# Ordering the second layer's attention start behind the residual save, and marker semaphores around the softmax steps of DVE and Pool

A Trainium2 kernel in raw Bass, reviewed for correctness before it was run.

## The reference

~~~python
import math
import jax, jax.numpy as jnp
from jax import lax
import numpy as np
D_MODEL = 1024
BATCH = 1
SEQ = 1024
DEPTH = 2
HEAD_DIM = 64
N_HEADS_A = 8
N_HEADS_B = 8
W_A = N_HEADS_A * HEAD_DIM
W_B = N_HEADS_B * HEAD_DIM
DILATED_PAIRS = ((128, 1), (512, 4), (2048, 16))
DSW_BLOCK = 64
GRID_W = 64
NA_ROWS = 8
NA_COLS = 16
NA_COL_BLOCK = 16
NA_COL_REGION = NA_COL_BLOCK + NA_COLS
N_HEADS_C = D_MODEL // (2 * HEAD_DIM)
DIFF_BLOCK = 128
D_FF = -(-8 * D_MODEL // (3 * 256)) * 256
RMS_EPS = 1e-6
SUBLN_EPS = 1e-5
kernel_name = "hybrid_dilated_natten_diffattn_encoder"
def rmsnorm(x, g, eps=RMS_EPS):
    xf = x.astype(jnp.float32)
    y = xf * lax.rsqrt(jnp.mean(xf * xf, axis=-1, keepdims=True) + eps)
    return (y * g.astype(jnp.float32)).astype(x.dtype)
def alibi_slopes(n):
    return jnp.exp2(-8.0 * jnp.arange(1, n + 1, dtype=jnp.float32) / n)
def lambda_init_fn(layer):
    return 0.8 - 0.6 * math.exp(-0.3 * layer)
def swiglu(h, w_gate, w_up, w_down):
    return (jax.nn.silu(h @ w_gate) * (h @ w_up)) @ w_down
def dilated_window_branch(q, k, v, slopes, window, dilation):
    B, H, T, Dh = q.shape
    half = window // (2 * dilation)
    L = T // dilation
    nb = -(-L // DSW_BLOCK)
    Lq = nb * DSW_BLOCK
    K = DSW_BLOCK + 2 * half
    def strided(a):
        return a.reshape(B, H, L, dilation, Dh).transpose(0, 1, 3, 2, 4)
    qs = jnp.pad(strided(q), ((0, 0), (0, 0), (0, 0), (0, Lq - L), (0, 0)))
    kpad = ((0, 0), (0, 0), (0, 0), (half, Lq - L + half), (0, 0))
    ks = jnp.pad(strided(k), kpad)
    vs = jnp.pad(strided(v), kpad)
    key_idx = np.arange(nb)[:, None] * DSW_BLOCK + np.arange(K)[None, :]
    kb = ks[:, :, :, key_idx, :]
    vb = vs[:, :, :, key_idx, :]
    qb = qs.reshape(B, H, dilation, nb, DSW_BLOCK, Dh)
    off = np.arange(K)[None, :] - half - np.arange(DSW_BLOCK)[:, None]
    key_j = key_idx - half
    valid = ((np.abs(off)[None] <= half)
             & (key_j[:, None, :] >= 0) & (key_j[:, None, :] < L))
    s = jnp.einsum('bhrnqd,bhrnkd->bhrnqk', qb, kb) * (HEAD_DIM ** -0.5)
    dist = (np.abs(off) * dilation).astype(np.float32)
    s = s - (slopes[:, None, None] * dist[None])[None, :, None, None]
    s = jnp.where(valid[None, None, None], s, -jnp.inf)
    m = jnp.max(s, axis=-1, keepdims=True)
    p = jnp.exp(s - m)
    l = jnp.sum(p, axis=-1, keepdims=True)
    o = jnp.einsum('bhrnqk,bhrnkd->bhrnqd', p, vb) / l
    lse = (m + jnp.log(l))[..., 0]
    o = o.reshape(B, H, dilation, Lq, Dh)[:, :, :, :L].transpose(0, 1, 3, 2, 4).reshape(B, H, T, Dh)
    lse = lse.reshape(B, H, dilation, Lq)[..., :L].transpose(0, 1, 3, 2).reshape(B, H, T)
    return o, lse
def dilated_mixture_attention(q, k, v):
    H = q.shape[1]
    slopes = alibi_slopes(H)
    outs, lses = [], []
    for window, dilation in DILATED_PAIRS:
        o, lse = dilated_window_branch(q, k, v, slopes, window, dilation)
        outs.append(o)
        lses.append(lse)
    wts = jax.nn.softmax(jnp.stack(lses, axis=0), axis=0)
    y = wts[0][..., None] * outs[0]
    for i in range(1, len(outs)):
        y = y + wts[i][..., None] * outs[i]
    return y
def neighborhood_attention(q, k, v, rpb):
    B, H, T, Dh = q.shape
    rows = T // GRID_W
    kh = min(NA_ROWS, rows)
    n_cb = GRID_W // NA_COL_BLOCK
    qg = q.reshape(B, H, rows, GRID_W, Dh)
    kg = k.reshape(B, H, rows, GRID_W, Dh)
    vg = v.reshape(B, H, rows, GRID_W, Dh)
    cb_start = np.clip(np.arange(n_cb) * NA_COL_BLOCK - NA_COLS // 2, 0, GRID_W - NA_COL_REGION)
    key_cols = cb_start[:, None] + np.arange(NA_COL_REGION)[None, :]
    q_cols = np.arange(GRID_W).reshape(n_cb, NA_COL_BLOCK)
    wc = np.clip(q_cols - NA_COLS // 2, 0, GRID_W - NA_COLS)[..., None]
    kc = key_cols[:, None, :]
    col_valid = (kc >= wc) & (kc < wc + NA_COLS)
    col_bias_idx = np.clip(kc - q_cols[..., None] + NA_COLS - 1, 0, 2 * NA_COLS - 2)
    scale = HEAD_DIM ** -0.5
    def row_step(r):
        rs = jnp.clip(r - kh // 2, 0, rows - kh)
        k_rows = lax.dynamic_slice_in_dim(kg, rs, kh, axis=2)
        v_rows = lax.dynamic_slice_in_dim(vg, rs, kh, axis=2)
        q_row = lax.dynamic_index_in_dim(qg, r, axis=2, keepdims=False)
        k_blk = k_rows[:, :, :, key_cols, :]
        v_blk = v_rows[:, :, :, key_cols, :]
        q_blk = q_row.reshape(B, H, n_cb, NA_COL_BLOCK, Dh)
        s = jnp.einsum('bhcqd,bhrckd->bhcqrk', q_blk, k_blk) * scale
        row_idx = (rs + jnp.arange(kh) - r + NA_ROWS - 1)[None, None, :, None]
        bias = rpb[:, row_idx, col_bias_idx[:, :, None, :]]
        s = s + bias[None].astype(jnp.float32)
        s = jnp.where(col_valid[:, :, None, :], s, -jnp.inf)
        p = jax.nn.softmax(s.reshape(B, H, n_cb, NA_COL_BLOCK, kh * NA_COL_REGION), axis=-1)
        p = p.reshape(s.shape)
        o = jnp.einsum('bhcqrk,bhrckd->bhcqd', p, v_blk)
        return o.reshape(B, H, GRID_W, Dh)
    out = lax.map(row_step, jnp.arange(rows))
    return out.transpose(1, 2, 0, 3, 4).reshape(B, H, T, Dh)
def differential_attention(q, k, v, lam):
    B, H, _, T, Dh = q.shape
    slopes = alibi_slopes(H)
    nq = T // DIFF_BLOCK
    q_blocks = q.reshape(B, H, 2, nq, DIFF_BLOCK, Dh).transpose(3, 0, 1, 2, 4, 5)
    kpos = jnp.arange(T)
    scale = Dh ** -0.5
    def block(args):
        qb, start = args
        s = jnp.einsum('bhiqd,bhikd->bhiqk', qb, k) * scale
        qpos = start + jnp.arange(DIFF_BLOCK)
        dist = jnp.abs(qpos[:, None] - kpos[None, :]).astype(jnp.float32)
        s = s - (slopes[:, None, None] * dist[None])[None, :, None]
        p = jax.nn.softmax(s, axis=-1)
        a = p[:, :, 0] - lam * p[:, :, 1]
        return jnp.einsum('bhqk,bhkd->bhqd', a, v)
    out = lax.map(block, (q_blocks, jnp.arange(nq) * DIFF_BLOCK))
    return out.transpose(1, 2, 0, 3, 4).reshape(B, H, T, 2 * Dh)
def even_mixer(h, w_in, w_out, rpb):
    B, T, _ = h.shape
    proj = (h @ w_in).astype(jnp.float32)
    cuts = np.cumsum([W_A, W_A, W_A, W_B, W_B])
    qa, ka, va, qb, kb, vb = jnp.split(proj, cuts, axis=-1)
    def heads(a):
        return a.reshape(B, T, -1, HEAD_DIM).transpose(0, 2, 1, 3)
    ya = dilated_mixture_attention(heads(qa), heads(ka), heads(va))
    yb = neighborhood_attention(heads(qb), heads(kb), heads(vb), rpb)
    y = jnp.concatenate([ya, yb], axis=1).transpose(0, 2, 1, 3).reshape(B, T, W_A + W_B)
    return y.astype(h.dtype) @ w_out
def odd_mixer(h, w_qkv, w_out, lam_q1, lam_k1, lam_q2, lam_k2, subln, layer):
    B, T, _ = h.shape
    proj = (h @ w_qkv).astype(jnp.float32)
    q, k, v = jnp.split(proj, 3, axis=-1)
    q = q.reshape(B, T, N_HEADS_C, 2, HEAD_DIM).transpose(0, 2, 3, 1, 4)
    k = k.reshape(B, T, N_HEADS_C, 2, HEAD_DIM).transpose(0, 2, 3, 1, 4)
    v = v.reshape(B, T, N_HEADS_C, 2 * HEAD_DIM).transpose(0, 2, 1, 3)
    lam_init = lambda_init_fn(layer)
    f32 = jnp.float32
    lam = (jnp.exp(jnp.sum(lam_q1.astype(f32) * lam_k1.astype(f32)))
           - jnp.exp(jnp.sum(lam_q2.astype(f32) * lam_k2.astype(f32))) + lam_init)
    y = differential_attention(q, k, v, lam)
    y = rmsnorm(y, subln, SUBLN_EPS) * (1.0 - lam_init)
    y = y.transpose(0, 2, 1, 3).reshape(B, T, N_HEADS_C * 2 * HEAD_DIM)
    return y.astype(h.dtype) @ w_out
def setup_inputs(seed: int = 0) -> dict:
    key = jax.random.key(seed)
    ks = jax.random.split(key, 24)
    f32 = jnp.float32
    def w(k, shape, fan_in):
        return jax.random.normal(k, shape, f32) * fan_in ** -0.5
    def gain(k, n):
        return 1.0 + 0.02 * jax.random.normal(k, (n,), f32)
    D = D_MODEL
    WC = N_HEADS_C * 2 * HEAD_DIM
    return {
        "x": jax.random.normal(ks[0], (BATCH, SEQ, D), f32),
        "a0_norm": gain(ks[1], D),
        "a0_w_in": w(ks[2], (D, 3 * W_A + 3 * W_B), D),
        "a0_w_out": w(ks[3], (W_A + W_B, D), W_A + W_B),
        "a0_rpb": 0.1 * jax.random.normal(ks[4], (N_HEADS_B, 2 * NA_ROWS - 1, 2 * NA_COLS - 1), f32),
        "f0_norm": gain(ks[5], D),
        "f0_w_gate": w(ks[6], (D, D_FF), D),
        "f0_w_up": w(ks[7], (D, D_FF), D),
        "f0_w_down": w(ks[8], (D_FF, D), D_FF),
        "a1_norm": gain(ks[9], D),
        "a1_w_qkv": w(ks[10], (D, 3 * WC), D),
        "a1_w_out": w(ks[11], (WC, D), WC),
        "a1_lam_q1": 0.1 * jax.random.normal(ks[12], (HEAD_DIM,), f32),
        "a1_lam_k1": 0.1 * jax.random.normal(ks[13], (HEAD_DIM,), f32),
        "a1_lam_q2": 0.1 * jax.random.normal(ks[14], (HEAD_DIM,), f32),
        "a1_lam_k2": 0.1 * jax.random.normal(ks[15], (HEAD_DIM,), f32),
        "a1_subln": gain(ks[16], 2 * HEAD_DIM),
        "f1_norm": gain(ks[17], D),
        "f1_w_gate": w(ks[18], (D, D_FF), D),
        "f1_w_up": w(ks[19], (D, D_FF), D),
        "f1_w_down": w(ks[20], (D_FF, D), D_FF),
        "final_norm": gain(ks[21], D),
    }
def reference(x, a0_norm, a0_w_in, a0_w_out, a0_rpb, f0_norm, f0_w_gate, f0_w_up, f0_w_down,
              a1_norm, a1_w_qkv, a1_w_out, a1_lam_q1, a1_lam_k1, a1_lam_q2, a1_lam_k2, a1_subln,
              f1_norm, f1_w_gate, f1_w_up, f1_w_down, final_norm):
    ffn_params = [(f0_norm, f0_w_gate, f0_w_up, f0_w_down),
                  (f1_norm, f1_w_gate, f1_w_up, f1_w_down)]
    for layer in range(DEPTH):
        if layer % 2 == 0:
            x = x + even_mixer(rmsnorm(x, a0_norm), a0_w_in, a0_w_out, a0_rpb)
        else:
            x = x + odd_mixer(rmsnorm(x, a1_norm), a1_w_qkv, a1_w_out,
                              a1_lam_q1, a1_lam_k1, a1_lam_q2, a1_lam_k2, a1_subln, layer)
        g, wg, wu, wd = ffn_params[layer]
        x = x + swiglu(rmsnorm(x, g), wg, wu, wd)
    return rmsnorm(x, final_norm)
_drawn_inputs = setup_inputs
def setup_inputs(seed=0):
    import zlib
    import numpy as np
    out = dict(_drawn_inputs(seed))
    spreads = {}
    factors = {'a0_norm': 5.161,
     'a0_rpb': 4.173,
     'f0_norm': 2.894,
     'a1_norm': 3.099,
     'a1_lam_q2': 200.0,
     'a1_subln': 26.054,
     'f1_norm': 14.59,
     'final_norm': 20.719}
    for name, (base, spread) in spreads.items():
        noise = np.random.default_rng([zlib.crc32(name.encode()), seed]).standard_normal(out[name].shape)
        drawn = base * np.exp(spread * noise) if base else spread * noise
        out[name] = __import__('jax').numpy.asarray(drawn.astype(out[name].dtype))
    for name, factor in factors.items():
        out[name] = (out[name] * factor).astype(out[name].dtype)
    return out
~~~

## The kernel before

This version failed with a data race:

~~~text
RaceCondition: Single-core race (core 0)
WRITE(XY_61) without proper synchronization with prior op READ(X_70) that updates x_saved to 16, but this WRITE only waited on x_saved >= 0. The prior op is SDMA packets on HWDGE queue of SP (qSPDynamicHW) engines 0,1,2,3,4,5,6,7,8,9,10,11,12,13,14,15 (#205 on engine 0).
Prior Instruction I-427 :  SP DMACopy wait:S[d_free]>=356 out=[dt.float32@x_scratch_set:[[8192, 128], [1, 8192]]] in=[dt.float32@X_70_set:[[8192, 128], [1, 8192]]] queue=qSPDynamicHW mode=Copy oob_is_err=True cce_op=AluOpType.bypass single_packet=False ant_dge_precooked=True  update:S[x_saved]+=16
Current Instruction I-5621 : DVE Memset out=[dt.float32@XY_61_set+256:[[512, 128], [1, 256]]] mode=Const constant=0  update:S[xy_zero]++1
~~~

Parts that the change does not touch are left out, as marked.

~~~python
import math
import numpy as np
import concourse.bass as bass
from concourse import mybir
D = 1024
T = 1024
KC = D // 128
DH = 64
F = 2816
FT = F // 128
NP = 8
NQ = T // 128
RMS_EPS = 1e-6
SUBLN_EPS = 1e-5
LAM_INIT = 0.8 - 0.6 * math.exp(-0.3)
GRID, ROWS, COLS = 64, 8, 16
BIG = 1e30
BIAS_W = T + (NQ - 1) * 128
EDGE_ROWS, MID_ROWS = 14, 10
TAB_B = (EDGE_ROWS + MID_ROWS) * GRID
PROJ = 3 * NP
W_ATTN = [0, PROJ + KC + 2 * FT]
W_OUT = [w + PROJ for w in W_ATTN]
W_FFN = [w + KC for w in W_OUT]
N_STRIPS = 2 * (PROJ + KC + 2 * FT)
# ... lines 26 to 37 left out
    return (first + 6) * GRID
def build(nc, x_in, wstrips, wdown, gains, subln, lams, ali_a, ali_c, tab_b, out):
    f32, f32r = mybir.dt.float32, mybir.dt.float32r
    ALU, ACT = mybir.AluOpType, mybir.ActivationFunctionType
    place = [-(-nc.sbuf_base // 64) * 64]
    def sb(name, shape, dt=f32):
        size = int(np.prod(shape[1:])) * 4
        t = nc.alloc_sbuf_tensor_at(name, shape, dt, offset=place[0])
        place[0] += -(-size // 32) * 32
        return t
    HH = sb("HH", [128, KC, T], f32r)
    HL = sb("HL", [128, KC, T], f32r)
    RSTD = sb("RSTD", [128, T])
    WS = sb("WS", [128, 2, 2, 1024], f32r)
    WR = sb("WR", [128, 2, 512])
    IDENT = sb("IDENT", [128, 128])
    ONES = sb("ONES", [128, 128])
    GAIN = sb("GAIN", [128, 5, KC])
    SUBG = sb("SUBG", [128, 2])
    NEGLAM = sb("NEGLAM", [128, 4])
    EPS = sb("EPS", [128, 2])
    ST = sb("ST", [128, 2, 8])
    region = place[0]
    XY = sb("XY", [128, 4, 128], f32r)
    KS = sb("KS", [128, 2, 2, T], f32r)
    QR = sb("QR", [128, 2, T])
    VS = sb("VS", [128, 2, NQ, 256], f32r)
    BIAS = sb("BIAS", [128, 2, 2, BIAS_W])
    AT = sb("AT", [128, 2, NQ, 2, 256], f32r)
    E0 = sb("E0", [128, T])
    E1 = sb("E1", [128, 2, T])
    YS = sb("YS", [128, 2, 256])
    assert place[0] <= nc.sbuf_usable_end
    place[0] = region
    X = sb("X", [128, KC, T])
    SQ = sb("SQ", [128, 2, T])
    ACC = sb("ACC", [128, T])
    shared = place[0]
    LV = sb("LV", [128, 4, DH])
    LP = sb("LP", [128, 2, DH])
    place[0] = shared
    YL = sb("YL", [128, 2, T])
    YH = sb("YH", [128, KC, T], f32r)
    YO = sb("YO", [128, KC, T], f32r)
    assert place[0] <= nc.sbuf_usable_end
    place[0] = shared
    DR = sb("DR", [128, 1024])
    DS = sb("DS", [128, 2, 1024], f32r)
    SIL = sb("SIL", [128, T])
    UT = sb("UT", [128, T])
    PROD = sb("PROD", [128, T])
    AH = sb("AH", [128, T], f32r)
    AL = sb("AL", [128, T], f32r)
    y_dram = nc.dram_tensor("y_scratch", [KC, 128, T], f32, kind="Internal").ap()
    x_dram = nc.dram_tensor("x_scratch", [128, KC, T], f32, kind="Internal").ap()
    PS = nc.alloc_psum_tensor("PS", [128, 8, 512], f32)
    S_BANK, T_BANK, PV_BANK, FILL_BANK = (0, 2), 4, 6, 7
    G_BANK, U_BANK, D_BANK, SSQ_BANK = 0, 2, 4, 4
    def banks(a, n, w=512):
        return PS[:, a:a + n, 0:w].rearrange("p a b -> p (a b)")
    def f(ap):
        return ap.bitcast(f32)
    S = {}
    for name in ("ones_ready ident_ready gains_full consts_ready lam_ready acc_zero "
                 "raw_full0 raw_full1 w_hi w_lo "
                 "x_full0 x_full1 x_full2 x_full3 x_saved "
                 "sq_done xhi_done xlo_done sadd ssq_done sqrt_done rstd_done "
                 "fill_done fill_evac kmul_done khi_done tv_done vhi_done vlo_done "
                 "xy_act xy_dve bias_full0 bias_full1 bneg_done qk_done ttr_done exp_done rec_done "
                 "p0_ready p1_ready c1_ready escaled t_done hi_done lo_done pv_done y_copy y_done "
                 "y_out0 y_out1 yl_full0 yl_full1 yhi_done ylo_done ysq_done yssq_done ysqrt_done yrec_done ynorm_done "
                 "op_done op_free g_done u_done gmul_done sil_done umul_done prod_done ahi_done alo_done "
                 "d_full d_hi d_lo d_done d_free xy_zero out_ready out_full").split():
        S[name] = nc.alloc_semaphore(name)
    def unit(P, n, m, kind):
        return 8 * P + 2 * (n // 2) + m if kind != "C" else 64 + 4 * (P - 8) + n // 2
    def t_count(P, n, m, kind):
        return 16 * P + 2 * n + m + 1 if kind != "C" else 128 + 8 * (P - 8) + n + 1
    def iterations(eng, body, head, layer):
        if layer == 0:
            with eng.Fori(0, 2) as i:
                head(2 * i, 0, "A")
                body(2 * i, 0, "A", "A", True)
                body(2 * i + 1, 1, "A", "AB", False)
            head(4, 0, "B")
            for P in range(4, 8):
                body(P, P % 2, "B", "B" if P < 7 else None, P < 7)
        else:
            head(8, 0, "C")
            with eng.Fori(0, 3) as i:
                for par in range(2):
                    body(8 + 2 * i + par, par, "C", "C", True)
            body(14, 0, "C", "C", True)
            body(15, 1, "C", None, False)
    FILLS = [(0, 0, 24), (1, 0, 24), (2, 0, 24), (3, 0, 12), (3, 12, 24), (4, 0, 24), (5, 0, 12), (5, 12, 24)]
    EVAC_AT = {1: 0, 2: 1, 3: 2, 5: 3, 6: 4}
    TV_AT = {2: 0, 4: 1}
    SPLIT_AT = {0: 4, 3: 5, 6: 6}
    def w_base(P):
        return 3 * P if not isinstance(P, int) or P < 8 else W_ATTN[1] + 3 * (P - 8)
    def strip_of(P, layer):
        return 3 * P if layer == 0 else 3 * P + (W_ATTN[1] - 24)
    def sync_program(e):
        def raw(w):
            for x in range(2):
                if not (isinstance(w, int) and w == 0):
                    e.wait_ge(S["w_lo"], 2 * w + x - 1)
                e.dma_start(WR[:, x, :], wstrips[w, x]).then_inc(S[f"raw_full{x}"], 16)
        def load_x(src):
            for c in range(4):
                e.dma_start(X[:, 2 * c:2 * c + 2, :], src[:, 2 * c:2 * c + 2, :]).then_inc(S[f"x_full{c}"], 16)
        def bias(P, par, kind):
            e.wait_ge(S["ttr_done"], 16 * (P - 1) if not isinstance(P, int) or P else 0)
            if kind == "C":
                e.dma_start(BIAS[:, par, 0, :], ali_c[P - 8]).then_inc(S[f"bias_full{par}"], 16)
            else:
                src, w = (ali_a, BIAS_W) if kind == "A" else (tab_b, TAB_B)
                pair = P if kind == "A" else P - 4
                e.dma_start(BIAS[:, par, :, 0:w], src[pair]).then_inc(S[f"bias_full{par}"], 16)
        def attention(layer):
            P0 = 8 * layer
            kind = "AC"[layer]
            w0 = strip_of(P0, layer)
            raw(w0 + 2)
            e.wait_ge(S["rstd_done"], 2 * layer + 1)
            bias(P0, 0, kind)
            raw(w0 + 3)
            raw(w0 + 4)
            def body(P, par, kind, nxt, looks):
                if nxt is None:
                    return
                w = strip_of(P, layer)
                raw(w + 5)
                if nxt != "AB":
                    bias(P + 1, 1 - par, nxt)
                raw(w + 6)
                raw(w + 7)
            if layer == 0:
                with e.Fori(0, 2) as i:
                    for par in range(2):
                        P = 2 * i + par
                        w = strip_of(P, layer)
                        raw(w + 5)
                        e.wait_ge(S["ttr_done"], 16 * P)
                        e.dma_start(BIAS[:, 1 - par, :, :], ali_a[P + 1]).then_inc(S[f"bias_full{1 - par}"], 16)
                        raw(w + 6)
                        raw(w + 7)
                for P in range(4, 8):
                    body(P, P % 2, "B", "B" if P < 7 else None, True)
            else:
                iterations(e, body, lambda *a: None, 1)
        def out_projection(o):
            last = 8 * o + 7
            kind = "BC"[o]
            e.wait_ge(S["y_out0"], 16 * (32 if o == 0 else 48))
            e.wait_ge(S["y_out1"], 16 * (32 if o == 0 else 48))
            for k in range(KC):
                if k >= 2:
                    e.wait_ge(S["ylo_done"], 8 * o + k - 1)
                e.dma_start(YL[:, k % 2, :], y_dram[k]).then_inc(S[f"yl_full{k % 2}"], 16)
                if k == 1:
                    load_x(x_in if o == 0 else x_dram)
            with e.Fori(0, KC // 2) as i:
                for b in range(2):
                    raw(W_OUT[o] + 2 * i + b + 2)
        def ffn(n):
            e.wait_ge(S["op_done"], 16 * (n + 1))
            def body(t, last=False):
                w = W_FFN[n] + 2 * t
                e.wait_ge(S["d_lo"], FT * n + t)
                e.dma_start(DR[:, :], wdown[FT * n + t]).then_inc(S["d_full"], 16)
                if not last:
                    raw(w + 2)
                    raw(w + 3)
            with e.Fori(0, FT - 1) as t:
                body(t)
            body(FT - 1, last=n == 1)
        e.dma_start(GAIN[:, :, :], gains).then_inc(S["gains_full"], 16)
        e.dma_start(LV[:, :, :], lams.partition_broadcast(128)).then_inc(S["gains_full"], 16)
        e.dma_start(SUBG[:, 0:1], subln).then_inc(S["gains_full"], 16)
        for c in range(2):
            e.dma_start(X[:, 2 * c:2 * c + 2, :], x_in[:, 2 * c:2 * c + 2, :]).then_inc(S[f"x_full{c}"], 16)
        for x in range(2):
            e.dma_start(WR[:, x, :], wstrips[0, x]).then_inc(S[f"raw_full{x}"], 16)
        for c in range(2, 4):
            e.dma_start(X[:, 2 * c:2 * c + 2, :], x_in[:, 2 * c:2 * c + 2, :]).then_inc(S[f"x_full{c}"], 16)
        raw(1)
        attention(0)
        out_projection(0)
        ffn(0)
        e.wait_ge(S["d_free"], 4 + 16 * FT)
        e.dma_start(x_dram, X[:, :, :]).then_inc(S["x_saved"], 16)
        e.wait_ge(S["x_saved"], 16)
        attention(1)
        out_projection(1)
        ffn(1)
        for k in range(KC):
            e.wait_ge(S["out_ready"], k + 1)
            e.dma_start(out[:, k, :], X[:, k, :]).then_inc(S["out_full"], 16)
        e.wait_ge(S["out_full"], 16 * KC)
    def pool_program(e):
        e.memset(ONES[:, :], 1.0).then_inc(S["ones_ready"], 1)
        e.memset(IDENT[:, :], 0.0).then_inc(S["ident_ready"], 1)
        e.memset(EPS[:, 0:1], RMS_EPS).then_inc(S["ones_ready"], 1)
        e.memset(EPS[:, 1:2], SUBLN_EPS).then_inc(S["ones_ready"], 1)
        e.wait_ge(S["ident_ready"], 1)
        e.affine_select(out=IDENT[:, :], in_=IDENT[:, :], compare_op=ALU.not_equal, fill=1.0, base=0,
                        pattern=[[-1, 128]], channel_multiplier=1).then_inc(S["ident_ready"], 1)
        def norm1(P, n, kind):
            k0, nk = key_tiles(kind, n)
            e.wait_ge(S["rec_done"], 16 * P + 2 * n + 2)
            e.tensor_scalar(E1[:, n % 2, 0:128 * nk], E1[:, n % 2, 0:128 * nk], ST[:, n % 2, 5:6], None,
                            ALU.mult).then_inc(S["p1_ready"], 1)
        def head(P, par, kind):
            norm1(P, 0, kind)
        def body(P, par, kind, nxt, looks):
            for n in range(NQ):
                if n < NQ - 1:
                    norm1(P, n + 1, kind)
                elif looks:
                    norm1(P + 1, 0, kind)
        iterations(e, body, head, 0)
    def act_program(e):
        def w_split(w, slot, used=None):
            if used:
                e.wait_ge(S[used[0]], used[1])
            for x in range(2):
                e.wait_ge(S[f"raw_full{x}"], 16 * w + 16)
                e.activation(WS[:, slot, 0, 512 * x:512 * x + 512], WR[:, x, :], ACT.Copy).then_inc(S["w_hi"], 1)
        def prep_chunk(N, j, b):
            if not (isinstance(j, int) and 8 * N + j < 1):
                e.wait_ge(S["sadd"], 8 * N + j - 1)
            e.activation(SQ[:, b, :], X[:, j, :], ACT.Square).then_inc(S["sq_done"], 1)
            if N < 4:
                e.activation(HH[:, j, :], X[:, j, :], ACT.Copy, scale=GAIN[:, N, bass.ds(j, 1)]).then_inc(S["xhi_done"], 1)
        def root(N):
            e.wait_ge(S["ssq_done"], N + 1)
            e.activation(RSTD[:, :], banks(SSQ_BANK, 2), ACT.Sqrt, scale=1.0 / D, bias=EPS[:, 0:1]).then_inc(S["sqrt_done"], 1)
        def xy(P, par, n):
            e.wait_ge(S["fill_evac"], 6 * P + (5 if n < 4 else 6))
            e.wait_ge(S["qk_done"], 16 * P + 2 * n)
            q = QR[:, par, 128 * n:128 * n + 128]
            e.activation(XY[0:64, 0, :], q[0:64], ACT.Copy).then_inc(S["xy_act"], 1)
            e.activation(XY[64:128, 1, :], q[64:128], ACT.Copy).then_inc(S["xy_act"], 1)
        def exp(P, n, m, kind):
            k0, nk = key_tiles(kind, n)
            e.wait_ge(S["ttr_done"], 16 * P + 2 * n + m + 1)
            t = (E0[:, 0:128 * nk] if m == 0 else E1[:, n % 2, 0:128 * nk])
            e.activation(t, t, ACT.Exp, scale=-1.0, bias=ST[:, n % 2, m:m + 1],
                         accum_out=ST[:, n % 2, 2 + m:3 + m]).then_inc(S["exp_done"], 1)
        def escale(P, n):
            e.wait_ge(S["c1_ready"], 8 * P + n + 1 - 64)
            e.activation(E1[:, n % 2, :], E1[:, n % 2, :], ACT.Copy, scale=ST[:, n % 2, 6:7]).then_inc(S["escaled"], 1)
        def khi(P, par, kk):
            e.wait_ge(S["kmul_done"], 2 * P + kk + 1)
            c = 512 * kk
            e.activation(KS[0:64, par, 0, c:c + 512], PS[0:64, FILL_BANK, :], ACT.Copy).then_inc(S["khi_done"], 1)
            e.activation(KS[64:128, par, 1, c:c + 512], PS[64:128, FILL_BANK, :], ACT.Copy).then_inc(S["khi_done"], 1)
        def vhi(P, par, vv, kind):
            e.wait_ge(S["tv_done"], 2 * P + vv + 1)
            if kind == "C":
                dst = VS[:, par, 4 * vv:4 * vv + 4, 0:128]
                src = PS[:, PV_BANK, :].rearrange("p (k d) -> p k d", k=4)
            else:
                dst = VS[:, par, 4 * vv:4 * vv + 4, :].rearrange("p k (m s d) -> p k m s d", m=2, s=2)[:, :, :, 0, :]
                src = PS[:, PV_BANK, :].rearrange("p (k m d) -> p k m d", k=4, m=2)
            e.activation(dst, src, ACT.Copy).then_inc(S["vhi_done"], 1)
        def hi(P, n, m, kind):
            k0, nk = key_tiles(kind, n)
            b = m if kind != "C" else (n // 2) % 2
            e.wait_ge(S["t_done"], t_count(P, n, m, kind))
            e.wait_ge(S["pv_done"], unit(P, n, m, kind) + 1)
            c = 128 * (n % 2)
            e.activation(AT[:, b, k0:k0 + nk, 0, c:c + 128],
                         banks(T_BANK, 2)[:, 0:128 * nk].rearrange("p (k q) -> p k q", k=nk),
                         ACT.Copy).then_inc(S["hi_done"], 1)
        def y_copy(P, n, m, kind):
            u = unit(P, n, m, kind)
            e.wait_ge(S["pv_done"], u + 3)
            e.wait_ge(S[f"y_out{m}"], 64 * P + 16 * (n // 2))
            e.activation(YS[0:64, m, :], PS[64:128, PV_BANK, 0:256], ACT.Copy).then_inc(S["y_copy"], 1)
        def y_dma(P, n, m, kind):
            e.wait_ge(S["y_done"], unit(P, n, m, kind) + 1)
# ... lines 321 to 326 left out
        def attention(layer):
            P0, kind = 8 * layer, "AC"[layer]
            w0 = strip_of(P0, layer)
            w_split(w0 + 1, 1, ("u_done", FT * layer) if layer else None)
            w_split(w0 + 2, 0, ("fill_done", 6 * P0 + 2))
            vhi(P0, 0, 0, kind)
# ... lines 333 to 376 left out
        def out_projection(o):
# ... lines 378 to 391 left out
            N = 2 * o + 1
            e.wait_ge(S["fill_done"], 48 * (o + 1))
            with e.Fori(0, KC // 2) as i:
                for b in range(2):
                    j = 2 * i + b
                    w_split(W_OUT[o] + j + 1, (b + 1) % 2, ("op_done", 16 * o + 2 * j))
                    e.wait_ge(S["op_free"], 16 * o + 2 * j + 2 + 4)
                    prep_chunk(N, j, b)
            root(N)
        def ffn(n):
            def body(t, first=False, last=False, final=False):
                TT = FT * n + t
                if not first:
                    e.wait_ge(S["d_full"], 16 * TT)
                    e.wait_ge(S["d_done"], 16 * (TT - 1))
                    e.activation(DS[:, 0, :], DR[:, :], ACT.Copy).then_inc(S["d_hi"], 1)
                    e.wait_ge(S["prod_done"], TT)
                    e.activation(AH[:, :], PROD[:, :], ACT.Copy).then_inc(S["ahi_done"], 1)
                if not last:
                    w_split(W_FFN[n] + 2 * t + 1, 1, ("op_done", 16 * (n + 1)) if first else ("u_done", TT))
                    e.wait_ge(S["gmul_done"], TT + 1)
                    e.activation(SIL[:, :], banks(G_BANK, 2), ACT.Silu).then_inc(S["sil_done"], 1)
                    if not final:
                        w_split(W_FFN[n] + 2 * t + 2, 0, ("g_done", TT + 1))
            body(0, first=True)
            with e.Fori(1, FT - 1) as t:
# ... lines 418 to 420 left out
            N = 2 * n + 2
# ... lines 422 to 437 left out
        attention(1)
        out_projection(1)
        ffn(1)
    def dve_program(e):
        def w_split(w, slot):
            for x in range(2):
                e.wait_ge(S["w_hi"], 2 * w + x + 1)
                c = 512 * x
                e.tensor_tensor(WS[:, slot, 1, c:c + 512], WR[:, x, :], f(WS[:, slot, 0, c:c + 512]),
                                ALU.subtract).then_inc(S["w_lo"], 1)
        def zero_acc(N):
            if N:
                e.wait_ge(S["ssq_done"], N)
            e.memset(ACC[:, :], 0.0).then_inc(S["acc_zero"], 1)
        def prep_chunk(N, j, b):
            e.wait_ge(S["sq_done"], 8 * N + j + 1)
            e.wait_ge(S["acc_zero"], N + 1)
            if not (isinstance(j, int) and 8 * N + j == 0):
                e.wait_ge(S["sadd"], 8 * N + j)
            e.tensor_tensor(ACC[:, :], ACC[:, :], SQ[:, b, :], ALU.add).then_inc(S["sadd"], 1)
            if N < 4:
                e.wait_ge(S["xhi_done"], 8 * N + j + 1)
                e.scalar_tensor_tensor(out=HL[:, j, :], in0=X[:, j, :], scalar=GAIN[:, N, bass.ds(j, 1)],
                                       in1=f(HH[:, j, :]), op0=ALU.mult, op1=ALU.subtract).then_inc(S["xlo_done"], 1)
        def root(N):
            e.wait_ge(S["sqrt_done"], N + 1)
            e.reciprocal(RSTD[:, :], RSTD[:, :]).then_inc(S["rstd_done"], 1)
            e.wait_ge(S["rstd_done"], N + 1)
        def evac(P, par, k, layer):
            e.wait_ge(S["fill_done"], 6 * P + k + 1)
            half = k % 2
            c = 512 * half
            ps = PS[:, FILL_BANK, :]
            r = RSTD[:, c:c + 512]
            if k < 2:
                e.tensor_tensor(QR[:, par, c:c + 512], ps, r, ALU.mult).then_inc(S["fill_evac"], 1)
            elif k >= 4:
                e.wait_ge(S["tv_done"], 2 * P + 2)
                e.scalar_tensor_tensor(out=QR[:, par, c:c + 512], in0=ps, scalar=-DH ** -0.5, in1=r,
                                       op0=ALU.mult, op1=ALU.mult).then_inc(S["fill_evac"], 1)
            else:
                e.tensor_tensor(ps, ps, r, ALU.mult).then_inc(S["kmul_done"], 1)
                e.wait_ge(S["khi_done"], 4 * P + 2 * half + 2)
                e.tensor_tensor(KS[64:128, par, 0, c:c + 512], ps[0:64], f(KS[0:64, par, 0, c:c + 512]), ALU.subtract)
                e.tensor_tensor(KS[0:64, par, 1, c:c + 512], ps[64:128], f(KS[64:128, par, 1, c:c + 512]),
                                ALU.subtract).then_inc(S["fill_evac"], 1)
        def vlo(P, par, vv, kind):
            e.wait_ge(S["vhi_done"], 2 * P + vv + 1)
            if kind == "C":
                v = VS[:, par, 4 * vv:4 * vv + 4, :]
                dst, high = v[:, :, 128:256], v[:, :, 0:128]
                src = PS[:, PV_BANK, :].rearrange("p (k d) -> p k d", k=4)
            else:
                v = VS[:, par, 4 * vv:4 * vv + 4, :].rearrange("p k (m s d) -> p k m s d", m=2, s=2)
                dst, high = v[:, :, :, 1, :], v[:, :, :, 0, :]
                src = PS[:, PV_BANK, :].rearrange("p (k m d) -> p k m d", k=4, m=2)
            e.tensor_tensor(dst, src, f(high), ALU.subtract).then_inc(S["vlo_done"], 1)
        def xy(P, par, n):
            e.wait_ge(S["fill_evac"], 6 * P + (5 if n < 4 else 6))
            e.wait_ge(S["qk_done"], 16 * P + 2 * n)
            q = QR[:, par, 128 * n:128 * n + 128]
            e.tensor_copy(XY[64:128, 0, :], q[0:64])
            e.tensor_copy(XY[0:64, 1, :], q[64:128])
            e.wait_ge(S["xy_act"], 16 * P + 2 * n + 2)
            e.tensor_tensor(XY[0:64, 2, :], q[0:64], f(XY[0:64, 0, :]), ALU.subtract)
            e.tensor_tensor(XY[64:128, 3, :], q[64:128], f(XY[64:128, 1, :]), ALU.subtract).then_inc(S["xy_dve"], 1)
        def ttr(P, par, n, m, kind):
            k0, nk = key_tiles(kind, n)
            e.wait_ge(S["qk_done"], 16 * P + 2 * n + m + 1)
            c = bias_start(kind, n)
            t = (E0[:, 0:128 * nk] if m == 0 else E1[:, n % 2, 0:128 * nk])
            e.tensor_tensor_reduce(out=t, in0=banks(S_BANK[m], 2)[:, 0:128 * nk],
                                   in1=BIAS[:, par, m if kind != "C" else 0, c:c + 128 * nk],
                                   scale=1.0, scalar=3e38, op0=ALU.add, op1=ALU.min,
                                   accum_out=ST[:, n % 2, m:m + 1]).then_inc(S["ttr_done"], 1)
        def recip(P, n, m):
            e.wait_ge(S["exp_done"], 16 * P + 2 * n + m + 1)
            e.reciprocal(ST[:, n % 2, 4 + m:5 + m], ST[:, n % 2, 2 + m:3 + m]).then_inc(S["rec_done"], 1)
        def norm0(P, n, kind):
            k0, nk = key_tiles(kind, n)
            e.wait_ge(S["rec_done"], 16 * P + 2 * n + 1)
            e.tensor_scalar(E0[:, 0:128 * nk], E0[:, 0:128 * nk], ST[:, n % 2, 4:5], None,
                            ALU.mult).then_inc(S["p0_ready"], 1)
        def factors(P, n):
            e.wait_ge(S["exp_done"], 16 * P + 2 * n + 2)
            e.reciprocal(ST[:, n % 2, 4:6], ST[:, n % 2, 2:4]).then_inc(S["rec_done"], 1)
            e.wait_ge(S["rec_done"], 128 + 8 * P + n + 1 - 64)
            e.tensor_tensor(ST[:, n % 2, 6:7], ST[:, n % 2, 5:6], NEGLAM[:, 2:3], ALU.mult).then_inc(S["c1_ready"], 1)
        def combine(P, n):
            e.wait_ge(S["escaled"], 8 * P + n + 1 - 64)
            e.scalar_tensor_tensor(out=E0[:, :], in0=E0[:, :], scalar=ST[:, n % 2, 4:5], in1=E1[:, n % 2, :],
                                   op0=ALU.mult, op1=ALU.add).then_inc(S["p0_ready"], 1)
        def lo(P, n, m, kind):
            k0, nk = key_tiles(kind, n)
            b = m if kind != "C" else (n // 2) % 2
            e.wait_ge(S["hi_done"], t_count(P, n, m, kind))
            c = 128 * (n % 2)
            e.tensor_tensor(AT[:, b, k0:k0 + nk, 1, c:c + 128],
                            banks(T_BANK, 2)[:, 0:128 * nk].rearrange("p (k q) -> p k q", k=nk),
                            f(AT[:, b, k0:k0 + nk, 0, c:c + 128]), ALU.subtract).then_inc(S["lo_done"], 1)
        def y_add(P, n, m, kind):
            if kind == "C":
                b = (n // 2) % 2
                e.wait_ge(S["pv_done"], unit(P, n, m, kind) + 3)
                e.wait_ge(S[f"y_out{b}"], 16 * (32 + 2 * (P - 8) + n // 4))
                e.tensor_copy(YS[:, b, :], PS[:, PV_BANK, 0:256]).then_inc(S["y_done"], 1)
            else:
                e.wait_ge(S["y_copy"], unit(P, n, m, kind) + 1)
                e.tensor_tensor(YS[0:64, m, :], PS[0:64, PV_BANK, 0:256], YS[0:64, m, :],
                                ALU.add).then_inc(S["y_done"], 1)
        def bias_ready(P, par, kind):
            e.wait_ge(S[f"bias_full{par}"], 8 * P - 8 * par + 16)
        def negate(P, par):
            bias_ready(P, par, "B")
            for m in range(2):
                e.tensor_scalar(BIAS[:, par, m, 0:TAB_B], BIAS[:, par, m, 0:TAB_B], -1.0, None,
                                ALU.mult).then_inc(S["bneg_done"], 1)
        def attention(layer):
            P0, kind = 8 * layer, "AC"[layer]
            w0 = strip_of(P0, layer)
            w_split(w0 + 1, 1)
            e.memset(f(XY[:, 2:4, :]), 0.0).then_inc(S["xy_zero"], 1)
            e.wait_ge(S["xy_zero"], layer + 1)
            evac(P0, 0, 0, layer)
            w_split(w0 + 2, 0)
            evac(P0, 0, 1, layer)
            vlo(P0, 0, 0, kind)
            evac(P0, 0, 2, layer)
            vlo(P0, 0, 1, kind)
            evac(P0, 0, 3, layer)
            evac(P0, 0, 4, layer)
            w_split(w0 + 3, 1)
            evac(P0, 0, 5, layer)
            def softmax(P, par, n, kind):
                ttr(P, par, n, 0, kind)
                ttr(P, par, n, 1, kind)
            def start(P, par, kind):
                bias_ready(P, par, kind)
                if kind == "B":
                    negate(P, par)
                    e.wait_ge(S["bneg_done"], 2 * (P - 4) + 2)
                xy(P, par, 0)
                softmax(P, par, 0, kind)
                xy(P, par, 1)
                if kind == "C":
                    factors(P, 0)
                    combine(P, 0)
                else:
                    recip(P, 0, 0)
                    norm0(P, 0, kind)
                    recip(P, 0, 1)
            def body(P, par, kind, nxt, looks):
                w = strip_of(P, layer)
                for n in range(NQ):
                    go = n < NQ - 1 or looks
                    Pn, nn, parn = (P, n + 1, par) if n < NQ - 1 else (P + 1, 0, 1 - par)
                    if n in EVAC_AT and nxt:
                        evac(P + 1, 1 - par, EVAC_AT[n], layer)
                    lo(P, n, 0, kind)
                    if go:
                        if n == NQ - 1:
                            bias_ready(P + 1, 1 - par, kind)
                            if kind == "B":
                                e.wait_ge(S["bneg_done"], 2 * (P + 1 - 4) + 2)
                        softmax(Pn, parn, nn, kind)
                    if n < NQ - 2:
                        xy(P, par, n + 2)
                    elif looks:
                        xy(P + 1, 1 - par, n - 6)
                    if kind == "C":
                        if go:
                            factors(Pn, nn)
                    else:
                        if go:
                            recip(Pn, nn, 0)
                            norm0(Pn, nn, kind)
                        lo(P, n, 1, kind)
                        if go:
                            recip(Pn, nn, 1)
                    if nxt and n in TV_AT:
                        vlo(P + 1, 1 - par, TV_AT[n], kind)
                    if kind == "C" and go:
                        combine(Pn, nn)
                    if nxt == "B" and n == 3:
                        negate(P + 1, 1 - par)
                    if n % 2:
                        y_add(P, n, 0, kind)
                    if nxt and n in SPLIT_AT:
                        w_split(w + SPLIT_AT[n], (par + SPLIT_AT[n]) % 2)
                    if n % 2 and kind != "C":
                        y_add(P, n, 1, kind)
                if nxt:
                    evac(P + 1, 1 - par, 5, layer)
            iterations(e, body, start, layer)
        def out_projection(o):
# ... lines 633 to 642 left out
            N = 2 * o + 1
# ... lines 644 to 646 left out
            with e.Fori(0, KC // 2) as i:
                for b in range(2):
                    j = 2 * i + b
                    w_split(W_OUT[o] + j + 1, (b + 1) % 2)
                    for h in range(2):
                        e.wait_ge(S["op_done"], 16 * o + 2 * j + h + 1)
                        xs = X[:, j, 512 * h:512 * h + 512]
                        e.tensor_tensor(xs, PS[:, 2 * b + h, :], xs, ALU.add).then_inc(S["op_free"], 1)
                    prep_chunk(N, j, b)
            root(N)
        def ffn(n):
            def body(t, first=False, last=False, final=False):
                TT = FT * n + t
                if not first:
                    e.wait_ge(S["u_done"], TT)
                    e.tensor_tensor(UT[:, :], banks(U_BANK, 2), RSTD[:, :], ALU.mult).then_inc(S["umul_done"], 1)
                    e.wait_ge(S["d_hi"], TT)
                    e.tensor_tensor(DS[:, 1, :], DR[:, :], f(DS[:, 0, :]), ALU.subtract).then_inc(S["d_lo"], 1)
                    e.wait_ge(S["sil_done"], TT)
                    e.wait_ge(S["umul_done"], TT)
                    e.tensor_tensor(PROD[:, :], SIL[:, :], UT[:, :], ALU.mult).then_inc(S["prod_done"], 1)
                    e.wait_ge(S["ahi_done"], TT)
                    e.tensor_tensor(AL[:, :], PROD[:, :], f(AH[:, :]), ALU.subtract).then_inc(S["alo_done"], 1)
                if not last:
                    w_split(W_FFN[n] + 2 * t + 1, 1)
                for ev in range(16):
# ... lines 673 to 676 left out
                    if ev == 5 and not last:
                        e.wait_ge(S["g_done"], TT + 1)
                        g = banks(G_BANK, 2)
                        e.tensor_tensor(g, g, RSTD[:, :], ALU.mult).then_inc(S["gmul_done"], 1)
                    if ev == 8 and not last and not final:
                        w_split(W_FFN[n] + 2 * t + 2, 0)
# ... lines 683 to 687 left out
            N = 2 * n + 2
# ... lines 689 to 703 left out
        e.tensor_scalar(NEGLAM[:, 2:3], NEGLAM[:, 3:4], -LAM_INIT, None, ALU.add).then_inc(S["consts_ready"], 1)
        e.sem_inc(S["op_free"], 4)
        e.sem_inc(S["d_free"], 4)
        zero_acc(0)
        for j in range(KC):
# ... lines 709 to 719 left out
    def pe_program(e):
# ... lines 721 to 843 left out
        def out_projection(o):
# ... lines 845 to 853 left out
            with e.Fori(0, KC // 2) as i:
                for b in range(2):
                    j = 2 * i + b
                    w = W_OUT[o] + j
                    for h in range(2):
                        ps = PS[:, 2 * b + h, :]
                        e.wait_ge(S["op_free"], 16 * o + 2 * j + h + 1)
                        for k in range(KC):
                            if h == 0 and k % 4 == 0:
# ... lines 863 to 865 left out
                            last = three(ps, WS[:, b, 0, 128 * k:128 * k + 128], WS[:, b, 1, 128 * k:128 * k + 128],
                                         YH[:, k, 512 * h:512 * h + 512], YO[:, k, 512 * h:512 * h + 512],
                                         k == 0, k == KC - 1)
                        last.then_inc(S["op_done"], 1)
        def ffn(n):
            N = 2 * n + 1
            def body(t, first=False, last=False):
                TT = FT * n + t
                w = W_FFN[n] + 2 * t
                if first:
                    e.wait_ge(S["op_free"], 4 + 16 * (n + 1))
                e_next = 0
                for step in range(16):
                    if not last:
# ... lines 880 to 882 left out
                        if step == 0:
                            e.wait_ge(S["sil_done"], TT)
                        if step == 8:
                            if first:
                                ssq(N)
                            e.wait_ge(S["umul_done"], TT)
                        for c in (c0, c0 + 1):
                            if h == 0 and c % 4 == 0:
# ... lines 891 to 896 left out
                        if step in (7, 15):
                            mm.then_inc(S["g_done" if gate else "u_done"], 1)
                    if not first and step >= 4:
                        until = 16 if step == 15 else (step - 3) * 16 // 12
                        while e_next < until:
                            ev = e_next
                            if ev == 0:
                                e.wait_ge(S["alo_done"], TT)
                                e.wait_ge(S["d_lo"], TT)
                                e.wait_ge(S["rstd_done"], N + 1)
# ... lines 907 to 917 left out
        e.wait_ge(S["ident_ready"], 2)
        e.sem_inc(S["pv_done"], 2)
        attention(0)
        out_projection(0)
# ... lines 922 to 972 left out
def kernel(x, a0_norm, a0_w_in, a0_w_out, a0_rpb, f0_norm, f0_w_gate, f0_w_up, f0_w_down,
# ... lines 974 to 1004 left out
    aps = [nc.dram_tensor(k, list(v.shape), mybir.dt.from_np(v.dtype), kind="ExternalInput").ap()
           for k, v in arrays.items()]
    out = nc.dram_tensor("out", [128, KC, T], mybir.dt.float32, kind="ExternalOutput").ap()
# ... lines 1008 to 1012 left out
~~~

## The change

The attention buffers of layer 1 share SBUF with the residual X, which SP copies to `x_scratch` after the first FFN. The vector engine now waits for `x_saved` before its first write into that shared region, so the save has finished reading X before XY, KS, QR or VS are refilled. Two new semaphores, `dve_passed` and `pool_passed`, are raised after the waits that precede the score reduction on DVE and the normalisation on Pool. Each of those waits then sits on its own small instruction ahead of the compute instruction.

~~~diff
--- before.py
+++ after.py
@@ -105,9 +105,9 @@
                  "fill_done fill_evac kmul_done khi_done tv_done vhi_done vlo_done "
                  "xy_act xy_dve bias_full0 bias_full1 bneg_done qk_done ttr_done exp_done rec_done "
                  "p0_ready p1_ready c1_ready escaled t_done hi_done lo_done pv_done y_copy y_done "
                  "y_out0 y_out1 yl_full0 yl_full1 yhi_done ylo_done ysq_done yssq_done ysqrt_done yrec_done ynorm_done "
-                 "op_done op_free g_done u_done gmul_done sil_done umul_done prod_done ahi_done alo_done "
+                 "dve_passed pool_passed op_done op_free g_done u_done gmul_done sil_done umul_done prod_done ahi_done alo_done "
                  "d_full d_hi d_lo d_done d_free xy_zero out_ready out_full").split():
         S[name] = nc.alloc_semaphore(name)
     def unit(P, n, m, kind):
         return 8 * P + 2 * (n // 2) + m if kind != "C" else 64 + 4 * (P - 8) + n // 2
@@ -245,8 +245,9 @@
                         pattern=[[-1, 128]], channel_multiplier=1).then_inc(S["ident_ready"], 1)
         def norm1(P, n, kind):
             k0, nk = key_tiles(kind, n)
             e.wait_ge(S["rec_done"], 16 * P + 2 * n + 2)
+            e.sem_inc(S["pool_passed"], 1)
             e.tensor_scalar(E1[:, n % 2, 0:128 * nk], E1[:, n % 2, 0:128 * nk], ST[:, n % 2, 5:6], None,
                             ALU.mult).then_inc(S["p1_ready"], 1)
         def head(P, par, kind):
             norm1(P, 0, kind)
@@ -505,8 +506,9 @@
             k0, nk = key_tiles(kind, n)
             e.wait_ge(S["qk_done"], 16 * P + 2 * n + m + 1)
             c = bias_start(kind, n)
             t = (E0[:, 0:128 * nk] if m == 0 else E1[:, n % 2, 0:128 * nk])
+            e.sem_inc(S["dve_passed"], 1)
             e.tensor_tensor_reduce(out=t, in0=banks(S_BANK[m], 2)[:, 0:128 * nk],
                                    in1=BIAS[:, par, m if kind != "C" else 0, c:c + 128 * nk],
                                    scale=1.0, scalar=3e38, op0=ALU.add, op1=ALU.min,
                                    accum_out=ST[:, n % 2, m:m + 1]).then_inc(S["ttr_done"], 1)
@@ -555,8 +557,10 @@
         def attention(layer):
             P0, kind = 8 * layer, "AC"[layer]
             w0 = strip_of(P0, layer)
             w_split(w0 + 1, 1)
+            if layer:
+                e.wait_ge(S["x_saved"], 16)
             e.memset(f(XY[:, 2:4, :]), 0.0).then_inc(S["xy_zero"], 1)
             e.wait_ge(S["xy_zero"], layer + 1)
             evac(P0, 0, 0, layer)
             w_split(w0 + 2, 0)
~~~

## The check

The check is the build for the chip, then a run in the instruction-level simulator with its race detector on. The run must end, and the outputs must be finite and agree with the reference within bounds. The ways it can end:

A. it passes
B. a data race: two accesses to the same memory (SBUF, PSUM or DRAM) that nothing orders, a PSUM bank conflict among them
C. a semaphore race: a wait that different increments can meet, or an increment or clear that is not ordered with a wait and can change what the wait sees
D. deadlock or hang: instructions wait on each other for ever, whether the build finds the cycle, the simulator stops, or the run times out
E. NaN or inf turns up in an output or on the way
F. wrong values: finite, but they differ from the reference by more than the check allows
G. a read of memory that was never written or still holds another tile's data, or an access out of bounds
H. the build refuses the kernel: no space, an operand or instruction that the hardware rules do not allow, or a check of the builder such as low-precision accumulation
I. the chip stops the program with an error

## The review, before the run

**The reported race.** From `region`, XY takes bytes 0–2048 of a partition, KS runs to 18432, QR to 26624 and VS to 43008. X takes 0–32768, so XY, KS, QR and the start of VS all lie on X. The save reads all of X. SP waits for it, but DVE did not. The new `e.wait_ge(S["x_saved"], 16)` precedes the layer-1 memset in DVE program order, and `x_saved` is raised exactly once, by 16.

**Other writers over X in layer 1.**
- DVE: `evac` into QR and KS, `xy` and `vlo` all follow the wait on the same engine.
- ACT `khi` into KS waits for `kmul_done`, which DVE raises after the wait.
- ACT `xy` waits for `fill_evac >= 53`, also after it.
- ACT `vhi` into VS waits for `tv_done`. The transposes read QR, so they must follow DVE's evacuations. That PE wait is in a part not shown, but layer 0 relies on the same path.
- SP's BIAS load starts at byte 43008, beyond X, and SP itself waits for `x_saved` first.

**Can the new wait deadlock?** The save needs `d_free >= 4 + 16*FT`, which DVE's FFN evacuations supply earlier. The `w_split(w0 + 1, 1)` before the wait needs strip 77. The last trip of `ffn(0)` loads strips 76 and 77 (`raw(w + 2)`, `raw(w + 3)` with w = 74) before SP reaches the save. SP's later `raw(w0 + 2)` needs only `w_lo` from that split. There is no cycle.

**New semaphores.** `dve_passed` reaches 256 (16 pairs of 16 reductions) and `pool_passed` 64. Nothing waits on either, so no wait can be met by a wrong increment. There are about 79 semaphores against the 256 on the core, of which some are reserved. `sem_inc` moves the wait onto an earlier instruction of the same in-order stream. Places with two consecutive waits already depend on such a wait holding for later instructions, so ordering is kept. No data path changes.

**Layer-1 counts.**
- `bias_full0`: 4 loads in layer 0, so P=8 needs 8*8+16 = 80, the fifth. P=9 on the other buffer needs 72-8+16 = 80, also its fifth.
- `rec_done`: 128 after layer 0, then one per block. `128 + 8 * P + n + 1 - 64` gives 129 at P=8, n=0.
- `y_out`: 32 per buffer, then two per pair, so `16 * (32 + 2 * (P - 8) + n // 4)` names the previous use of YS. The final 16*48 is right.
- AT: `pv_done >= unit + 1` with the initial 2 means unit-2 is finished, the last user of that buffer.
- Strips: body(14) splits 98, 99 and 100, where 100 is `W_OUT[1]`. SP loads match, ending at 151 of 152.

**Reuse in layer 1.** E0 is rewritten by `ttr` only after `lo`, which waits for `hi_done` and hence the transposes. E1 alternates; its previous block was consumed by `combine`, behind `escaled`. ST column 6 is rewritten only after `combine` has waited for the scale's reader. The `load_x(x_dram)` over attention buffers follows both `y_out` waits, and its DRAM data follows `x_saved`.

**Least trust.** The simulator had stopped at the start of layer 1. Kind C on PE and ACT, and the sub-layer norm steps (`ysq_done`, `yssq_done`, `ynorm_done`), are largely in omitted lines. No completed value comparison for this version is shown. A second race there or a numeric error is the residual risk. The visible layer-1 bookkeeping is consistent, and the overlay order repeats layer 0's, which ran clean.

**Build and numerics.** No tile, shape or operand rule changes. The memset still goes through the fp32 view. The zero halves of XY[:, 2:4] are restored before `xy` fills the other halves.

Chances: A 62%, B 17%, C 3%, D 4%, E 2%, F 8%, G 1%, H 2%, I 1%.

Forecast: A

## The result

The version passed the check.

## Why

**The shared bytes.** Both overlays start at `region`. XY takes bytes 0–2048 of a partition, KS runs to 18432, QR to 26624 and VS to 43008. X takes 0–32768. The earlier run stopped on exactly this overlap: SP's save of X, READ(X_70), against DVE's memset of `XY[:, 2:4, :]`, which "only waited on x_saved >= 0". SP waited for its own DMA, but that put no order on DVE's memset.

**What orders them now.** `e.wait_ge(S["x_saved"], 16)` stands before the memset in DVE's stream. The save is the only instruction that raises `x_saved`, once, by 16, so the wait can be met only after the full increment. DVE's later writes (`evac`, `xy`, `vlo`) follow in the same stream. ACT's `khi` and `xy` inherit the order: `khi` waits for `kmul_done >= 17` and `xy` for `fill_evac >= 53`, both raised by DVE after the wait. ACT's `vhi` waits for `tv_done`, which PE raises in lines left out.

**No cycle.** On SP, strips 76 and 77 are loaded in the last trip of `ffn(0)` (w = 74, `raw(w + 2)`, `raw(w + 3)`). The save follows, then `raw(w0 + 2)`. On DVE, the FFN evacuations that bring `d_free` to 4 + 16*22 = 356 come first, then the split of strip 77, then the new wait. Everything the save needs precedes the wait.

**The guard `if layer:`.** In code order DVE runs layer 0's attention, then the FFN work that raises `d_free`; SP issues the save after that. Without the guard, DVE would wait in layer 0 for a save that itself waits for DVE's later increments, and both would stop. Not run. Placing the wait after the memset would leave the reported race as it was. Not run.

**BIAS against ACC and the FFN buffers.** The first layer-1 load writes bytes 43008–50688. ACC ends at 45056, and DR and DS follow it. For DR and DS, SP's `d_free` wait ahead of the save already follows the last down projection, which consumed them. `x_saved` does not order ACC's reader. `e.wait_ge(S["rstd_done"], 2 * layer + 1)` does: the value 3 comes after the square sum that reads ACC, which itself comes after the down projection has been added into X.

**Counts in layer 1.** `bias_full0` has four loads behind it, so P = 8 needs 80. `rec_done` stands at 128, so the first block needs 129. Each `y_out` ends at 48 transfers. For `rec_done`, layer 0's two-per-block count would have asked for 130 at P = 8, n = 0, which only a later `factors` in the same DVE stream could bring. Not run.

**The markers.** `dve_passed` reaches 256 and `pool_passed` 64. The change introduces both names and adds no wait on either, so they cannot satisfy a wait wrongly. The compute instruction stays behind the marker in the same stream.

**What is not settled.** No run shown has the new wait without the markers, so their effect is unknown. The earlier run reached layer 1's memset, so layer 0's `ttr` and `norm1` had gone through without markers and no fault had been reported. Layer 1's `ttr` without its marker is not run. The pass also does not say how much numerical margin remains.

## On a chip

No chip run is shown. The Trainium skill's page on ScalarE activation LUTs describes Exp and Sqrt as table approximations with errors of up to 165 and 58 ULP measured for inputs in [1, 2); whether the simulator reproduces those errors is not shown, so the margin on a chip is open. How the marker increments behave there is open too, but by the code no wait depends on them.

## The review in hindsight

The forecast was right. The deciding step was to lay out both overlays in bytes, list every layer-1 writer over X, and tie each to the new DVE wait, `vhi` through a PE wait in lines left out. The deadlock question was then closed with strip numbers: 76 and 77 are loaded before the save.

There is one real flaw. The review cleared the BIAS load with "SP's BIAS load starts at byte 43008, beyond X, and SP itself waits for `x_saved` first." Being beyond X does not mean the bytes are free: ACC occupies 40960–45056, and DR and DS come next. SP's `d_free` wait ahead of the save covers DR and DS, but the wait on `x_saved` says nothing about the reader of ACC. There the access is safe because of `e.wait_ge(S["rstd_done"], 2 * layer + 1)`, which the review did not name. The same byte table, carried past X to SQ, ACC and the FFN buffers, would have shown it.

The 17% for a second race was fair, since the earlier run had stopped at the start of layer 1.

## What to carry to other kernels

When buffers overlay each other at fixed addresses, write out the byte ranges of every tensor in each overlay, and for each new writer name the last reader and the last writer of every range it touches. A DMA's completion wait on the issuing engine orders only that engine; any other engine that reuses the bytes needs its own wait, or one inherited through a semaphore raised after such a wait. When a wait goes into code shared by several passes, check that the increment it needs is not made later than the wait in the first pass.
